# A change to a kernel

A Trainium2 kernel in Tile. Each change is traced through the code before it is run; then its result is given, and at the end why.

## The inputs

From the reference program:

~~~python
D_MODEL = 1024
BATCH = 1
SEQ = 512
DEPTH = 1
GLA_HEADS = 4
GLA_DK = 128
GLA_DV = 256
GLA_GATE_RANK = 16
GLA_GATE_NORM = 16.0
GLA_CHUNK = 64
SWA_HEADS = 16
SWA_KV_HEADS = 4
SWA_HEAD_DIM = 64
SWA_WINDOW = 128
SWA_BLOCK = 128
ROPE_THETA = 500000.0
ROPE_DIM = SWA_HEAD_DIM // 4
PEER_HEADS = 8
PEER_NKEYS = 128
PEER_EXPERTS = PEER_NKEYS * PEER_NKEYS
PEER_QDIM = 256
PEER_TOPK = 16
PEER_TOKEN_BLOCK = 128
NORM_EPS = 1e-6
GLA_KW = GLA_HEADS * GLA_DK
GLA_VW = GLA_HEADS * GLA_DV
SWA_QW = SWA_HEADS * SWA_HEAD_DIM
SWA_KVW = SWA_KV_HEADS * SWA_HEAD_DIM
IN_SPLITS = (GLA_KW, GLA_KW, GLA_VW, GLA_VW, GLA_GATE_RANK, SWA_QW, SWA_KVW, SWA_KVW, D_MODEL, D_MODEL)
IN_WIDTH = sum(IN_SPLITS)
IN_SPLIT_POINTS = tuple(int(v) for v in np.cumsum(IN_SPLITS)[:-1])
kernel_name = 'hybrid_gla_swa_sink_peer'
_drawn_inputs = setup_inputs
def setup_inputs(seed: int = 0) -> dict:
    key = jax.random.key(seed)
    ks = jax.random.split(key, 17)
    f32 = jnp.float32
    nrm = lambda k, shape, scale: jax.random.normal(k, shape, f32) * scale
    return {
        'x': nrm(ks[0], (BATCH, SEQ, D_MODEL), 1.0),
        'norm_mix_g': 1.0 + nrm(ks[1], (DEPTH, D_MODEL), 0.02),
        'w_in': nrm(ks[2], (DEPTH, D_MODEL, IN_WIDTH), D_MODEL ** -0.5),
        'w_gk2': nrm(ks[3], (DEPTH, GLA_GATE_RANK, GLA_KW), GLA_GATE_RANK ** -0.5),
        'b_gk': nrm(ks[4], (DEPTH, GLA_KW), 0.1),
        'gla_norm_g': 1.0 + nrm(ks[5], (DEPTH, GLA_DV), 0.02),
        'q_norm_g': 1.0 + nrm(ks[6], (DEPTH, SWA_HEAD_DIM), 0.02),
        'k_norm_g': 1.0 + nrm(ks[7], (DEPTH, SWA_HEAD_DIM), 0.02),
        'attn_sinks': nrm(ks[8], (DEPTH, SWA_HEADS), 0.1),
        'w_branch_a': nrm(ks[9], (DEPTH, GLA_VW, D_MODEL), GLA_VW ** -0.5),
        'w_branch_b': nrm(ks[10], (DEPTH, SWA_QW, D_MODEL), SWA_QW ** -0.5),
        'w_out': nrm(ks[11], (DEPTH, D_MODEL, D_MODEL), D_MODEL ** -0.5),
        'norm_ffn_g': 1.0 + nrm(ks[12], (DEPTH, D_MODEL), 0.02),
        'w_peer_q': nrm(ks[13], (DEPTH, D_MODEL, PEER_HEADS * PEER_QDIM), D_MODEL ** -0.5),
        'peer_sub_keys': nrm(ks[14], (DEPTH, PEER_HEADS, 2, PEER_NKEYS, PEER_QDIM // 2), (PEER_QDIM // 2) ** -0.5),
        'peer_u': nrm(ks[15], (DEPTH, PEER_EXPERTS, D_MODEL), D_MODEL ** -0.5),
        'peer_v': nrm(ks[16], (DEPTH, PEER_EXPERTS, D_MODEL), D_MODEL ** -0.5),
    }
def setup_inputs(seed=0):
    import zlib
    import numpy as np
    out = dict(_drawn_inputs(seed))
    spreads = {}
    factors = {'norm_mix_g': 3.965,
     'b_gk': 4.169,
     'gla_norm_g': 8.0,
     'q_norm_g': 8.0,
     'k_norm_g': 8.0,
     'attn_sinks': 8.0,
     'norm_ffn_g': 8.0,
     'w_peer_q': 3.943,
     'peer_sub_keys': 3.952,
     'peer_u': 4.374,
     'peer_v': 3.92}
    for name, (base, spread) in spreads.items():
        noise = np.random.default_rng([zlib.crc32(name.encode()), seed]).standard_normal(out[name].shape)
        drawn = base * np.exp(spread * noise) if base else spread * noise
        out[name] = __import__('jax').numpy.asarray(drawn.astype(out[name].dtype))
    for name, factor in factors.items():
        out[name] = (out[name] * factor).astype(out[name].dtype)
    return out
~~~

## The kernel

This version passes the check below. Parts that the changes do not touch are left out, as marked.

~~~python
from contextlib import ExitStack
import numpy as np
import concourse.bass as bass
import concourse.tile as tile
from concourse import mybir
from concourse._compat import with_exitstack
F32 = mybir.dt.float32
F32R = mybir.dt.float32r
BF = mybir.dt.bfloat16
I32 = mybir.dt.int32
U32 = mybir.dt.uint32
AF = mybir.ActivationFunctionType
OP = mybir.AluOpType
AX = mybir.AxisListType
PSUM = bass.MemoryType.PSUM
DRAM = bass.MemoryType.DRAM
D = 1024
T = 512
NT = 4
KB = 8
EPS = 1e-6
NEG = -1e30
SM = dict(gmix=(0, 8), gffn=(8, 16), glag=(16, 18), bgk=(18, 22), qg=(22, 86), kg=(86, 150),
          sink=(150, 166), cos=(166, 198), sin=(198, 230))
NSM = 230
WB = (2, 3)
NGA = 6
NXU = 6
XNB = {0: (0, 1, 2, 3), 1: (4, 5), 2: (6, 7)}
RS = (2, 2, 3, 4, 5, 5, 5, 6, 6, 7, 8, 9, 9, 9, 11, 11, 11, 11, 12, 12, 12, 14, 14, 14, 15, 16)
DVELO = 20
NWARM = 11
POOLLO = 6
DS = (1, 3, 5, 7, 9, 11, 13, 16)
LO = ((0, 2, 16, 0), (2, 2, 8, 32), (4, 4, 4, 48), (8, 8, 1, 64))
GH = [[f"gk{h}", f"gq{h}", f"gv{h}", f"gv{h}"] for h in range(4)]
UNITS = (["skv"] * 4 + ["glr"] + ["sq"] * 8 + ["gr"] * 8 + ["gb"] * 8
         + GH[0] + GH[1] + ["wb"] * WB[0] + GH[2] + ["wb"] * (WB[1] - WB[0]) + GH[3] + ["wb"] * (8 - WB[1])
         + ["ga"] * NGA + ["wa", "ga"] * (8 - NGA) + ["wa"] * NGA + ["wo"] * 8 + ["wpq"] * 16)
NB = 128
N0 = 88
NRP = 10
NOO = 4
AHEAD = 3
LEAD = 17
TAIL = 5
SLACK = 3.0
DUTY = 0.97
LAND = 14.0
POOLQ = 9.0
GL = 6
HD = (3, 2, 2, 3, 2, 2, 2, 0, 0)
XG = 24
XR = 128 // XG
XS = -(-128 // XR)
XP_ = XG * XR
TG = 128 + XG
TB = 128 - XG
TD = T - TG
CT, CL = 32, 8
NGR = (TD - 128) // 4
NCT = (TD - 128 - CL) // CT
GA, GB = NCT * 4 * CT, (1 + 128 // CL) * 4 * CL
GO = GA + 4 * CL
assert NCT * CT + CL == TD - 128
CQ = CT // 4
PIECES = [(0, GA, 0, NCT * CT, CT), (GA, GA + GB, NCT * CT, TD, CL)] if CL < CT else [(0, GA + GB, 0, TD, CT)]
PHASES = [(0, N0), (N0, N0 + 20), (N0 + 20, NB)]
KEEP = N0 // 2 - NRP
VORD = [[*range(2 * KEEP, N0), *range(2 * KEEP)] if lo == 0 else [*range(lo, hi)] for lo, hi in PHASES]
QORD = [b // 4 for o in VORD for b in o[::4]]
DENSE = [(kind, b) for (lo, hi), o in zip(PHASES, VORD) for kind in "UV" for b in (range(lo, hi) if kind == "U" else o)]
assert KEEP % 2 == 0 and N0 % 4 == 0
@with_exitstack
def tile_block(ctx, tc, xT, wst, smalls, wgk2, keysT, uT, vv, uv_rows, out):
    nc = tc.nc
    ctx.enter_context(tc.manual_schedule())
    P = ctx.enter_context(tc.tile_pool(name="keep", bufs=1, side="left"))
    PS = ctx.enter_context(tc.tile_pool(name="psum", bufs=1, space=PSUM))
    sF = ctx.enter_context(ExitStack())
    F = sF.enter_context(tc.tile_pool(name="front", bufs=1, side="right"))
    xt = F.tile([128, KB, T], F32, name="xt", tag="gr")
    sm = P.tile([128, NSM], F32, name="sm")
    nc.sync.dma_start(sm, smalls)
    def S(n):
        return sm[:, SM[n][0]:SM[n][1]]
    ones = F.tile([128, 128], F32, name="ones")
    nc.vector.memset(ones, 1.0)
    eps = P.tile([128, 1], F32, name="eps")
    nc.vector.memset(eps, EPS)
    jp = F.tile([128, 128], I32, name="jp")
    nc.gpsimd.iota(jp, pattern=[[1, 128]], base=0, channel_multiplier=-1)
    ident = P.tile([128, 128], F32, name="ident")
    nc.vector.tensor_scalar(ident, jp, 0.0, None, op0=OP.is_equal)
    DR = ctx.enter_context(tc.tile_pool(name="scratch", bufs=1, space=DRAM))
    g3 = DR.tile([NB // 4 * 128 * 512, 1], F32, name="g3")
    zero = F.tile([128, 128], F32, name="zero")
    nc.gpsimd.memset(zero, 0.0)
    zq = [0]
    def zero_fill():
        if zq[0] < 16:
            nc.sync.dma_start(g3.rearrange("(n p a b) c -> n p a (b c)", n=16, p=128, b=128)[zq[0]],
                              zero[:, None, :].to_broadcast([128, 8, 128]))
            zq[0] += 1
    class Stream:
        def __init__(self, nraw, nsp, ahead):
            self.src, self.raw, self.hi, self.sp = [], {}, {}, {}
            self.nraw, self.nsp, self.ahead = nraw, nsp, ahead
            self.nd = self.nh = self.ns = 0
            self.lo_eng = lambda u: nc.gpsimd
            self.defer, self.goal, self.more = False, 0, 0
        def tile(self, tag, dt, u, n):
            k = u - len(UNITS)
            if k >= 0 and k % (n + 1) == n:
                return Dn.tile([128, 1024], dt, name=f"{tag}{u}", tag=tag + "x", bufs=1)
            return P.tile([128, 1024], dt, name=f"{tag}{u}", tag=tag, bufs=n)
        def dmas(self, n):
            while self.nd < min(n, len(self.src)):
                r = self.tile("raw", F32, self.nd, self.nraw)
                if self.nd:
                    nc.sync.dma_start(r, self.src[self.nd])
                self.raw[self.nd] = r
                self.nd += 1
        def first(self, u, j):
            if j == 0:
                self.hi[u] = self.tile("whi", F32R, u, self.nsp)
                self.sp[u] = (self.hi[u], P.tile([128, 1024], F32R, name=f"wlo{u}", tag="wlo", bufs=self.nsp))
                self.nh = self.ns = u + 1
            hi, lo = [x[:, j * 512:(j + 1) * 512] for x in self.sp[u]]
            r = self.raw[u][:, j * 512:(j + 1) * 512]
            nc.scalar.copy(hi, r)
            nc.vector.tensor_tensor(lo, r, hi.bitcast(F32), OP.subtract)
        def his(self, n):
            while self.nh < min(n, len(self.src)):
                u = self.nh
                self.dmas(u + 1)
                hi = self.tile("whi", F32R, u, self.nsp)
                nc.scalar.copy(hi, self.raw[u])
                self.hi[u] = hi
                self.nh += 1
        def splits(self, n):
            while self.ns < min(n, len(self.src)):
                u = self.ns
                self.his(u + 1)
                r, hi = self.raw.pop(u), self.hi.pop(u)
                lo = P.tile([128, 1024], F32R, name=f"wlo{u}", tag="wlo", bufs=self.nsp)
                self.lo_eng(u).tensor_tensor(lo, r, hi.bitcast(F32), OP.subtract)
                self.sp[u] = (hi, lo)
                self.ns += 1
        def get(self, u):
            self.dmas(u + self.nraw + 1)
            self.goal = u + 1 + self.ahead
            self.splits(u + 1 if self.defer else self.goal)
            if self.more:
                self.his(self.goal + self.more)
            self.dmas(u + self.nraw + self.more + 1)
            return self.sp.pop(u)
# ... lines 158 to 172 left out
    warm = PS.tile([128, 128], F32, name="warm", tag="S2")
# ... lines 174 to 176 left out
    def unit(name):
        assert UNITS[pos[0]] == name, (UNITS[pos[0]], name, pos[0])
        pos[0] += 1
        return st.get(pos[0] - 1)
    mi, nm = [0], [4]
    def mbank(shape=None, dt=F32):
        mi[0] += 1
        return PS.tile(shape or [128, 512], dt, name=f"mm{mi[0]}", tag=f"M{mi[0] % nm[0]}")
    ones_acc = {}
    def split(hi_ap, lo_ap, src, lo_eng=None, hi_eng=None):
        (hi_eng or nc.scalar.copy)(hi_ap, src)
        (lo_eng or nc.gpsimd).tensor_tensor(lo_ap, src, hi_ap.bitcast(F32), OP.subtract)
# ... lines 189 to 214 left out
    def tables(n):
        nc.scalar.preload_act_table_set(n)
    def newton(r, src, sc, m):
        nc.vector.tensor_scalar(m, src, sc, EPS, OP.mult, OP.add)
        nc.vector.tensor_tensor(m, m, r, OP.mult)
        nc.vector.tensor_tensor(m, m, r, OP.mult)
        nc.vector.tensor_scalar(m, m, -0.5, 1.5, OP.mult, OP.add)
        nc.vector.tensor_tensor(r, r, m, OP.mult)
    LNEXP = "natural_log_exp_and_others"
    hhi = P.tile([128, KB, T], F32R, name="hhi", tag="hhi")
    hlo = P.tile([128, KB, T], F32R, name="hlo", tag="hlo")
    sW = ctx.enter_context(ExitStack())
    W = sW.enter_context(tc.tile_pool(name="swa", bufs=1, side="left"))
    Bt = F.tile([128, 4, T], F32, name="Bt", tag="Bt")
# ... lines 229 to 239 left out
    rb = F.tile([128, T], F32, name="rb", tag="rb")
    rt = F.tile([128, 4, NT], F32, name="rt")[:, 0:2]
    def x_norm():
        for kb in range(KB):
            s = W.tile([128, T], F32, name="xsq", tag="t2", bufs=6)
# ... lines 245 to 252 left out
        ssq = PS.tile([128, 512], F32, name="ssq", tag="O")
        sst = PS.tile([128, 512], F32, name="sst", tag="PT")
# ... lines 255 to 262 left out
    H = (hhi, hlo)
    mcur = W.tile([128, 128], U32, name="mcur")
    nc.vector.tensor_scalar(mcur, jp, 0.0, None, op0=OP.is_le)
    mprev = W.tile([128, 128], U32, name="mprev")
    nc.vector.tensor_scalar(mprev, jp, 0.0, None, op0=OP.is_gt)
    fcur = W.tile([128, 128], F32, name="fcur")
    nc.vector.tensor_scalar(fcur, jp, 0.0, None, op0=OP.is_ge)
    fprev = W.tile([128, 128], F32, name="fprev")
    nc.vector.tensor_scalar(fprev, jp, 0.0, None, op0=OP.is_lt)
    mbd = F.tile([128, 128], U32, name="mbd")
    nc.vector.tensor_scalar(mbd, jp, 0.0, None, op0=OP.is_ge)
    nc.vector.memset(mbd[0:64, 64:128], 0)
    qg8 = W.tile([128, 64], F32, name="qg8")
    nc.vector.tensor_scalar(qg8, S("qg"), 0.125, None, op0=OP.mult)
    kgq = W.tile([128, 64], F32, name="kgq")
    nc.vector.tensor_copy(kgq[:, 0:16], S("kg")[:, 0:16])
    nc.vector.tensor_tensor(kgq[:, 16:], S("kg")[:, 16:], qg8[:, 16:], OP.mult)
    nsink = W.tile([128, 16], F32, name="nsink")
# ... lines 281 to 283 left out
    qrot = W.tile([128, 4, NT, 8], F32, name="qrot")
# ... lines 285 to 287 left out
    sq = F.tile([128, NT, 1024], F32, name="sqraw", tag="gb")
    sk = W.tile([128, NT, 256], F32, name="skraw")
    sv = W.tile([128, NT, 256], F32, name="sv")
    qT = F.tile([128, KB, T], F32, name="qT", tag="A16")
    kT = W.tile([128, 2, T], F32, name="kT")
    def heads_norm(raw, nt, t, g):
        nh = 8 // nt
        s = W.tile([128, T], F32, name="hsq", tag="t2", bufs=6)
        r3 = raw.rearrange("p t (h d) -> p (t h) d", d=64)
        r4 = raw.rearrange("p t (h d) -> p t h d", d=64)
        nc.scalar.activation(s.rearrange("p (t x) -> p t x", t=nt), raw, AF.Square)
        ss = W.tile([128, 8], F32, name="hss", tag="hss", bufs=4)
        nc.vector.tensor_reduce(ss, s.rearrange("p (h d) -> p h d", d=64), AX.X, OP.add)
        s1 = W.tile([128, 2, 8], F32, name="hsr", tag="hsr", bufs=4)
# ... lines 302 to 306 left out
        nc.vector.tensor_tensor(r3, r3, g[:, None, :].to_broadcast([128, 8, 64]), OP.mult)
        rotate(r4, [x[:, t:t + nt] for x in (cos, sin, cos, sin)], nt, nh)
    def rotate(r4, tabs, nt, nh):
        x1, x2 = r4[:, :, :, 0:8], r4[:, :, :, 8:16]
        tm = [W.tile([128, NT, 8, 8], F32, name=f"rp{i}", tag="rp", bufs=4)[:, 0:nt, 0:nh] for i in range(4)]
        for i, x in enumerate((x1, x2, x2, x1)):
            nc.vector.tensor_tensor(tm[i], x, tabs[i][:, :, None, :].to_broadcast([128, nt, nh, 8]), OP.mult)
        nc.vector.tensor_tensor(x1, tm[0], tm[1], OP.subtract)
        nc.vector.tensor_tensor(x2, tm[2], tm[3], OP.add)
    def transpose_to(dst, srcs, tag):
        p = PS.tile([128, 512], F32, name="tp", tag=tag)
        for i, s in enumerate(srcs):
            nc.tensor.transpose(p[:, i * 128:(i + 1) * 128], s, ident)
        nc.scalar.copy(dst, p[:, :len(srcs) * 128].rearrange("p (a b) -> p a b", b=128))
    def q_prep(c):
        def tr(t):
            transpose_to(qT[:, 4 * c:4 * c + 4, t * 128:(t + 1) * 128],
                         [sq[:, t, (4 * c + i) * 128:(4 * c + i + 1) * 128] for i in range(4)], "PT" if t % 2 else "O")
        raw = sq[:, :, c * 512:(c + 1) * 512]
        r4 = raw.rearrange("p t (h d) -> p t h d", d=64)
        ss = W.tile([128, NT, 8], F32, name="qss", tag="qss", bufs=3)
        rr = W.tile([128, NT * 8], F32, name="qsr", tag="qss", bufs=3)
        m_ = W.tile([128, NT * 8], F32, name="qsm", tag="qss", bufs=3)
        for t in range(NT):
            s = W.tile([128, T], F32, name="hsq", tag="t2", bufs=6)
# ... lines 332 to 340 left out
        for t in range(0, NT, 2):
            nc.vector.tensor_tensor(r4[:, t:t + 2], r4[:, t:t + 2], rr[:, 8 * t:8 * t + 16].rearrange(
                "p (t h) -> p t h", h=8)[:, :, :, None].to_broadcast([128, 2, 8, 64]), OP.mult)
        yield 4
        rotate(r4, [qrot[:, i] for i in range(4)], NT, 8)
        yield 9
        for t in range(NT):
# ... lines 348 to 351 left out
        def tr(t):
            transpose_to(kT[:, :, t * 128:(t + 1) * 128],
                         [sk[:, t, i * 128:(i + 1) * 128] for i in range(2)], "PT" if t % 2 else "O")
# ... lines 355 to 364 left out
    obh = F.tile([128, KB, T], F32R, name="obh", tag="obh")
    obl = F.tile([128, KB, T], F32R, name="obl", tag="obl")
    F.tile([128, 8], F32, name="fpad")
    def fillers():
        while fill:
            fill.pop(0)()
        st.splits(st.goal)
        st.dmas(st.goal + st.nraw - st.ahead)
    def swa():
        st_ = {}
        def a(i):
            t, kvb, hf = i // 4, (i // 2) % 2, i % 2
            sp = PS.tile([128, 2, 2, 256], F32, name="sp", tag="S2")
# ... lines 378 to 387 left out
            m = W.tile([128, 4, 128], F32, name="sm_", tag="t2", bufs=6)
# ... lines 389 to 397 left out
            stt = W.tile([128, 5, 4], F32, name="stt", tag="stt", bufs=4)
# ... lines 399 to 402 left out
            p = W.tile([128, 4, 128], F32, name="p_", tag="t2", bufs=6)
# ... lines 404 to 410 left out
        def b(i):
            t = i // 4
            p = st_[i]
            pt = PS.tile([128, 4, 128], F32, name="pt", tag="PT")
            for j in range(4):
                nc.tensor.transpose(pt[:, j], p[:, j], ident)
            pc = W.tile([128, 4, 128], F32, name="pc", tag="pc", bufs=2)
            nc.vector.tensor_tensor(pc, pt, fcur[:, None, :].to_broadcast([128, 4, 128]), OP.mult)
            pp = None
            if t:
                pp = W.tile([128, 4, 128], F32, name="pp", tag="pp", bufs=2)
                nc.vector.tensor_tensor(pp, pt, fprev[:, None, :].to_broadcast([128, 4, 128]), OP.mult)
            st_[i] = (pc, pp)
        def c(i):
            t, kvb, hf = i // 4, (i // 2) % 2, i % 2
            pc, pp = st_.pop(i)
            o = PS.tile([128, 2, 128], F32, name="o_", tag="M3" if i % 2 else "O")
            for q, pr in enumerate((pc, pp)[:1 + min(t, 1)]):
                for ab in range(2):
                    kv = kvb * 2 + ab
                    nc.tensor.matmul(o[64 * ab:64 * ab + 64], sv[:, t - q, kv * 64:kv * 64 + 64],
                                     pr[:, 2 * ab:2 * ab + 2, :], start=q == 0, stop=q == min(t, 1))
            return o
        def d(i, o):
            t, kvb, hf = i // 4, (i // 2) % 2, i % 2
            bs = slice(kvb * 4 + hf * 2, kvb * 4 + hf * 2 + 2)
            ts = slice(t * 128, t * 128 + 128)
            split(obh[:, bs, ts], obl[:, bs, ts], o, lo_eng=nc.vector)
# ... lines 439 to 454 left out
    def step(n=1):
        for _ in range(n):
            while side:
                try:
                    next(side[0])
                    break
                except StopIteration:
                    side.pop(0)
    def flush():
        while side:
            step()
    wait = [0]
    def tick():
        wait[0] -= 1
        while wait[0] <= 0 and side:
            try:
                wait[0] += next(side[0]) or 4
            except StopIteration:
                side.pop(0)
        wait[0] = max(wait[0], 0)
    side.append(x_norm())
    def evac(dst, src, t, dve=None):
        if t % 2 if dve is None else dve:
            nc.vector.tensor_scalar(dst, src, rt[:, 0, t:t + 1], None, op0=OP.mult)
        else:
            nc.scalar.activation(dst, src, AF.Copy, scale=rt[:, 0, t:t + 1])
# ... lines 481 to 489 left out
    ps = proj(w, H, bank=PS.tile([128, 2, 512], F32, name="glrp", tag="S2")[:, 0], each=tick)
    glr = W.tile([16, T], F32, name="glr")
    nc.scalar.copy(glr, ps[0:16, :])
    nc.vector.tensor_tensor(glr, glr, rb[0:16, :], OP.mult)
    wg2 = W.tile([16, T], F32, name="wg2")
    nc.sync.dma_start(wg2, wgk2)
    zm = W.tile([128, T], F32, name="zm")
    nc.gpsimd.memset(zm, 1.0)
    nc.gpsimd.memset(zm.rearrange("p (c s) -> p c s", s=64)[:, :, 0:1], 0.0)
    def decay():
        for h in range(4):
            z = PS.tile([128, T], F32, name="z", tag="PT" if h % 2 else "O")
            nc.tensor.matmul(z, wg2[:, h * 128:(h + 1) * 128], glr, start=True, stop=True)
            az = W.tile([128, T], F32, name="az", tag="t2", bufs=6)
# ... lines 504 to 506 left out
            mz = W.tile([128, T], F32, name="mz", tag="t2", bufs=6)
# ... lines 508 to 520 left out
    gr = F.tile([128, KB, T], F32, name="gr", tag="gr")
    NR = 3
    late, fill = [], []
    def gr_act(d):
        fill.append(lambda: nc.scalar.activation(gb[:, d], gr[:, d], AF.Tanh, scale=0.5))
        late.append(d)
    def gr_late():
        while fill:
            fill.pop(0)()
        while late:
            d = late.pop(0)
            nc.vector.scalar_tensor_tensor(gr[:, d], gb[:, d], 1.0, gr[:, d], OP.add, OP.mult)
    for d in range(8):
        w = unit("gr")
        if d == NR:
            flush()
            gb = F.tile([128, KB, T], F32, name="gb", tag="gb")
# ... lines 538 to 562 left out
    G = sG.enter_context(tc.tile_pool(name="gla", bufs=1, side="right"))
    oT = F.tile([128, 8, T], F32, name="oT", tag="A16")
    am = []
    for i in range(2):
        a_ = G.tile([128, NT, 128], F32, name=f"am{i}")
# ... lines 568 to 570 left out
    def rr_step(n=1):
        for _ in range(n):
            if side:
                g = side.pop(0)
                try:
                    next(g)
                    side.append(g)
                except StopIteration:
                    pass
    def mid():
        n = [0]
        def f():
            n[0] += 1
            if n[0] == 4:
                rr_step(1)
        return f
    def gla_units(h):
        for n in ("gk", "gq"):
            w = unit(f"{n}{h}")
            ps = proj(w, H)
            t_ = G.tile([128, T], F32, name=f"{n}{h}", tag=n, bufs=2)
# ... lines 592 to 595 left out
        v = G.tile([128, NT, 256], F32, name=f"v{h}", tag="v", bufs=2)
# ... lines 597 to 604 left out
    SC = 128 ** -0.5
    def gla(h):
        B = Bt[:, h]
# ... lines 608 to 610 left out
        qt = G.tile([128, T], F32, name="qt", tag="qt", bufs=1)
        kt = G.tile([128, T], F32, name="kt", tag="kt", bufs=1)
        tmp = lambda: G.tile([128, T], F32, name="gt", tag="gt", bufs=3)
# ... lines 614 to 625 left out
        dd = G.tile([128, 8], F32, name="dd", tag="dd", bufs=2)
# ... lines 627 to 631 left out
        dt = G.tile([128, NT], F32, name="dt", tag="dt", bufs=2)
# ... lines 633 to 635 left out
        a = PS.tile([128, 2, NT, 128], F32, name="att", tag="S2")
# ... lines 637 to 642 left out
        A = am[h % 2]
# ... lines 644 to 650 left out
        kp = PS.tile([128, 3, 128], F32, name="kp", tag="PT")
        for t in range(3):
            nc.tensor.transpose(kp[:, t], k[:, t * 128:t * 128 + 128], ident)
        ke = G.tile([128, 3, 128], F32, name="ke", tag="ke", bufs=1)
        nc.scalar.copy(ke, kp)
        yield
        s = PS.tile([128, 4, 256], F32, name="st", tag="S2")
# ... lines 658 to 660 left out
        for t in range(3):
            n = G.tile([128, 256], F32, name="state", tag="state", bufs=3)
# ... lines 663 to 668 left out
        for eb in range(2):
            es = slice(eb * 128, eb * 128 + 128)
            o = PS.tile([128, T], F32, name="og", tag="PT" if eb else "O")
# ... lines 672 to 679 left out
        for eb in range(2):
            s_ = G.tile([128, T], F32, name="gsq", tag="gt", bufs=3)
# ... lines 682 to 685 left out
        ss = PS.tile([128, T], F32, name="gss", tag="PT" if h % 2 else "O")
        nc.tensor.matmul(ss, ones, sqs[0], start=True, stop=True)
        tables(LNEXP)
        r = G.tile([128, T], F32, name="grr", tag="gr_", bufs=1)
        nc.scalar.activation(r, ss, AF.Ln, bias=eps, scale=1.0 / 256)
        nc.scalar.activation(r, r, AF.Exp, scale=-0.5)
        newton(r, ss, 1.0 / 256, G.tile([128, T], F32, name="gl", tag="gt", bufs=3))
# ... lines 693 to 696 left out
    def wb_units(ds):
        for d in ds:
            w = unit("wb")
            ps = proj(w, (obh, obl), each=mid())
            nc.vector.scalar_tensor_tensor(gb[:, d], gb[:, d], 1.0, ps, OP.add, OP.mult)
            yield
# ... lines 703 to 721 left out
    gat = F.tile([128, 4, T], F32, name="gat", tag="Bt")
    def ga_unit(d):
        w = unit("ga")
        ps = proj(w, H, each=mid())
        gas[d] = gat[:, d] if d < 4 else gr[:, d - 4]
        nc.vector.tensor_tensor(gas[d], ps, rb, OP.mult)
    def ga_act(d):
        nc.scalar.activation(gas[d], gas[d], AF.Tanh, scale=0.5)
    oah = F.tile([128, KB, T], F32R, name="oah", tag="obh")
    oal = F.tile([128, KB, T], F32R, name="oal", tag="obl")
    def oa_split(d):
        nc.vector.scalar_tensor_tensor(oT[:, d], gr[:, d], 0.5, oT[:, d], OP.mult, OP.mult)
        split(oah[:, d], oal[:, d], oT[:, d], lo_eng=(nc.vector if d % 2 else nc.gpsimd))
# ... lines 735 to 747 left out
    M = sM.enter_context(tc.tile_pool(name="merge", bufs=1, side="right"))
    mh = P.tile([128, KB, T], F32R, name="mh", tag="hhi")
    ml = P.tile([128, KB, T], F32R, name="ml", tag="hlo")
    mrs = {}
    def wa_unit(d):
        w = unit("wa")
        ps = proj(w, (oah, oal))
        r = M.tile([128, T], F32, name="mr", tag="mr", bufs=8)
        nc.vector.scalar_tensor_tensor(r, gas.pop(d), 1.0, ps, OP.add, OP.mult)
        nc.vector.tensor_tensor(r, r, gb[:, d], OP.add)
        mrs[d] = r
# ... lines 759 to 767 left out
    x2 = F.tile([128, KB, T], F32, name="xt2", tag="gr")
    nc.sync.dma_start(x2, xT)
    sM.close()
    bt4 = F.tile([128, 4, T], F32, name="bt4", tag="Bt")
    x1 = F.tile([128, KB, T], F32, name="x1T", tag="A16")
    XP = ctx.enter_context(tc.tile_pool(name="xtok", bufs=1, side="left"))
    ssq = PS.tile([128, 512], F32, name="ssq2", tag="S2")
    xtok = XP.tile([128, D], F32, name="xtok")
    xtk2 = XP.tile([128, D], F32, name="xtk2", tag="xtk2")
    misc = XP.tile([128, 512], F32, name="misc")
    w3 = XP.tile([128, 128], F32, name="w3")
    x2d = DR.tile([XP_, D], F32, name="x2d")
    x1s = DR.tile([128, NT, D], F32, name="x1s")
    x1t = F.tile([128, NT, D], F32, name="x1t", tag="gb")
    sR = ctx.enter_context(ExitStack())
    RA = sR.enter_context(tc.tile_pool(name="work", bufs=1, side="left"))
    def slot(dt=F32, name="oo", n=1024):
        return RA.tile([128, n], dt, name=name, tag="oo", bufs=NOO)
# ... lines 786 to 789 left out
    xuh = F.tile([128, KB, T], F32R, name="xuh", tag="obh")
    xul = F.tile([128, KB, T], F32R, name="xul", tag="obl")
    def x1_tail(d):
        if d >= 6:
            nc.tensor.matmul(ssq, ones, sqs.pop(d), start=(d == 6), stop=(d == 7))
        p = PS.tile([128, NT, 128], F32, name="tp", tag="PT" if d % 2 else "O")
        for t in range(NT):
            nc.tensor.transpose(p[:, t], x1[:, d, t * 128:(t + 1) * 128], ident)
        return p
# ... lines 799 to 815 left out
    xh = P.tile([128, KB, T], F32R, name="xh", tag="hhi")
    xl = P.tile([128, KB, T], F32R, name="xl", tag="hlo")
    tables(LNEXP)
    rb = F.tile([128, T], F32, name="rb2", tag="rb")
# ... lines 820 to 824 left out
    xn0 = F.tile([128, KB, 256], F32, name="xn0", tag="gr")
    XN, XU = (xh, xl), (xuh, xul)
    qpt = [xtk2[:, 0:T], xtk2[:, T:], misc[:, 0:T]]
    hr, qps = {}, {}
    def xn_hi(kb):
        h = bt4[:, kb % 4]
        nc.vector.scalar_tensor_tensor(h, x1[:, kb], S("gffn")[:, kb:kb + 1], rb, OP.mult, OP.mult)
        nc.scalar.copy(xh[:, kb], h)
        hr[kb] = h
    def xn_lo(kb):
        (nc.gpsimd if kb > 3 else nc.vector).tensor_tensor(xl[:, kb], hr[kb], xh[:, kb].bitcast(F32), OP.subtract)
        h = hr.pop(kb)
        nc.scalar.copy(xn0[:, kb, 0:128], h[:, 0:128])
        nc.scalar.copy(xn0[:, kb, 128:128 + XP_].rearrange("p (r t) -> p r t", t=XG),
                       h[:, None, 128:TG].to_broadcast([128, XR, XG]))
    def xtok_fill(dst, c, n, hf):
        p = mbank()
        for i in range(4):
            nc.tensor.transpose(p[0:n, i * 128:(i + 1) * 128], xn0[:, hf * 4 + i, c:c + n], ident)
        nc.scalar.copy(dst[0:n, hf * 512:(hf + 1) * 512], p[0:n, :])
    gate = RA.tile([128, NT, 8, 16], F32, name="gate")
# ... lines 846 to 852 left out
    def top16(jobs):
        for v, ix, src, tmp in jobs:
            nc.vector.max(v[:, 0:8], src)
        for v, ix, src, tmp in jobs:
            nc.vector.max_index(ix[:, 0:8], v[:, 0:8], src)
        for v, ix, src, tmp in jobs:
            nc.vector.match_replace(tmp, v[:, 0:8], src, NEG)
        for v, ix, src, tmp in jobs:
            nc.vector.max(v[:, 8:16], tmp)
        for v, ix, src, tmp in jobs:
            nc.vector.max_index(ix[:, 8:16], v[:, 8:16], tmp)
    nm[0] = 2
    def scores(hp):
        qp = qps.pop(hp)
        sc = PS.tile([128, NT, 128], F32, name="sc", tag=("PT", "O", "M2", "M3")[hp % 4])
# ... lines 868 to 879 left out
    def cands(h):
        top16([(best[:, t, h], posu[:, t, h], cdt[h % 2][:, t], c2t[t]) for t in range(NT)])
    for hp in range(17):
# ... lines 883 to 895 left out
        if hp == 1:
# ... lines 897 to 899 left out
            rtk = RA.tile([128, NT], F32, name="rtk")
# ... lines 901 to 903 left out
        if hp == NXU - 1:
# ... lines 905 to 908 left out
            Dn = ctx.enter_context(tc.tile_pool(name="dense", bufs=1, side="right"))
            R = sR.enter_context(tc.tile_pool(name="route", bufs=1, side="left"))
            idf = R.tile([128, NT, 2, 16, 8], BF, name="idf")
            idd = R.tile([128, NT, 16, 8], BF, name="idd")
            iof = R.tile([128, 128], F32, name="iof")
            nc.gpsimd.iota(iof, pattern=[[1, 128]], base=0, channel_multiplier=0, allow_small_or_imprecise_dtypes=True)
            qb = Dn.tile([128, 4096], F32, name="qb", tag="gbuf", bufs=2)
# ... lines 916 to 919 left out
        if hp == 9:
            c16 = R.tile([128, 16, 8], BF, name="c16")
            clo = R.tile([128, 16, 8], BF, name="clo")
            for c_, steps in ((c16, ((0, 16, 1, 0),)), (clo, LO)):
                for a0, na, st_, b0 in steps:
                    nc.gpsimd.iota(c_[:, a0:a0 + na], pattern=[[st_, na], [0, 8]], base=b0, channel_multiplier=0,
                                   allow_small_or_imprecise_dtypes=True)
    cands(7)
    gd = DR.tile([NB // 4, 128, GO], F32, name="gd")
    hs = DR.tile([KEEP, 128, 2 * TD], F32, name="hs")
    eidx, eid2 = [misc[:, a:b].bitcast(I32) for a, b in ((0, 128), (384, 384 + XS))]
    wgt, hd, wgt2, hd2 = [misc[:, a:b] for a, b in ((128, 256), (256, 384), (384 + XS, 384 + 2 * XS),
                                                    (384 + 2 * XS, 384 + 3 * XS))]
    def tree(dst, m):
        for n in (1, 2, 4):
            nc.vector.tensor_tensor(m[:, 0::2 * n], m[:, 0::2 * n], m[:, n::2 * n], OP.add)
            if n < 4:
                yield
        nc.vector.tensor_tensor(dst, m[:, 0], m[:, 8], OP.add)
    pb = R.tile([128, 2, NT, 128], BF, name="pb")
    pbf = pb.rearrange("p s t x -> p s (t x)")
    def kh(v):
        return v.rearrange("p (t k h) -> p t k h", t=NT, h=8)
    def positions():
        pf = posu.rearrange("p t h k -> p (t h k)")
        sl = [slot(dt, "pt_") for dt in (F32, F32, U32)]
        i3, i1, q, q2, m = sl[0][:, 0:512], sl[0][:, 512:], sl[1][:, 0:512], sl[1][:, 512:], sl[2][:, 0:512]
        nc.vector.tensor_scalar(i3, pf, 64.0, 0.75, OP.is_ge, OP.mult)
        nc.vector.tensor_scalar(i1, pf, 32.0, None, OP.is_ge)
        nc.vector.scalar_tensor_tensor(q, pf, 48.0, i3, OP.is_ge, OP.add)
        yield
        nc.vector.scalar_tensor_tensor(q2, q, 0.5, i1, OP.mult, OP.add)
        nc.vector.tensor_scalar(m, q2, -8.0, 15.0, OP.mult, OP.add)
        nc.vector.tensor_tensor(m, m, pf, OP.bitwise_and)
        nc.vector.tensor_copy(kh(pbf[:, 1]), m.rearrange("p (t h k) -> p t k h", t=NT, h=8))
    def eq_mult(t, sd):
        eq = R.tile([128, 16, 128], BF, name="eq", tag="eq", bufs=1)
        e4 = eq.rearrange("p a (k h) -> p a k h", h=8)
        pk = pb[:, sd, t].rearrange("p (k h) -> p k h", h=8)
        nc.vector.tensor_tensor(e4, pk[:, None].to_broadcast([128, 16, 16, 8]),
                                (c16 if sd else clo)[:, :, None, :].to_broadcast([128, 16, 16, 8]),
                                OP.is_equal if sd else OP.is_ge)
        ix = idf[:, t, 1] if sd else idd[:, t]
        nc.vector.tensor_tensor(e4, e4, ix[:, :, None, :].to_broadcast([128, 16, 16, 8]), OP.mult)
        return eq
    def decode(t):
        ij = R.tile([128, 2, 128], F32, name="ij", tag="ij", bufs=2)
        for sd in range(2):
            eq = eq_mult(t, sd)
            yield
            yield from tree(ij[:, sd], eq)
        gf = gate[:, t].rearrange("p h k -> p k h")
        if t == 0:
            nc.vector.scalar_tensor_tensor(eidx, ij[:, 0], 128.0, ij[:, 1], OP.mult, OP.add)
            nc.vector.tensor_copy(wgt.rearrange("p (k h) -> p k h", h=8), gf)
            return
        if t == 3:
            nc.vector.tensor_copy(w3.rearrange("p (k h) -> p k h", h=8), gf)
            place(ij)
            return
        eg = R.tile([128, 2, 128], F32, name="eg", tag="eg")
        gk = eg[:, 1]
        nc.vector.tensor_copy(gk.rearrange("p (k h) -> p k h", h=8), gf)
        if t == 1:
            nc.vector.scalar_tensor_tensor(eg[:, 0].bitcast(I32), ij[:, 0], 128.0, ij[:, 1], OP.mult, OP.add)
            def copy(r):
                n = min(XS, 128 - r * XS)
                nc.sync.dma_start(misc[r * XG:(r + 1) * XG, 384:384 + 2 * XS].rearrange("p (s k) -> p s k", s=2)[:, :, 0:n],
                                  eg[0:XG, :, r * XS:r * XS + n])
            gout.extend([lambda r=r: copy(r) for r in range(XR)])
        yield
        p = PS.tile([128, 3, 128], F32, name="ijp", tag="PT")
        for i, s_ in enumerate((ij[:, 0], ij[:, 1], gk)):
            nc.tensor.transpose(p[:, i], s_, ident)
        ijg = R.tile([128, 3, 128], F32, name="ijg", tag="ijg", bufs=2)
        nc.scalar.copy(ijg, p)
        ijgs[t] = ijg
    addr = XP.tile([128, 128], I32, name="addr")
    scs, heads = [], [[] for _ in range(8)]
    def place(ij):
        r4 = R.tile([128, 128], I32, name="r4")
        tk = R.tile([128, 4], I32, name="tk")
        nc.gpsimd.iota(tk[:, 0:1], pattern=[[0, 1]], base=0, channel_multiplier=1)
        nc.vector.tensor_scalar(tk[:, 1:2], tk[:, 0:1], 128 - CL, None, OP.bitwise_and)
        tf = R.tile([128, 4], F32, name="tf")
        nc.vector.tensor_copy(tf[:, 0:2], tk[:, 0:2])
        nc.vector.scalar_tensor_tensor(tf[:, 2:3], tf[:, 1:2], 3.0, tf[:, 0:1], OP.mult, OP.add)
        nc.vector.tensor_copy(r4, ij[:, 0])
        nc.vector.tensor_scalar(r4, r4, 3, None, OP.bitwise_and)
        a = ij[:, 1]
        nc.vector.scalar_tensor_tensor(a, ij[:, 0], 32.0, a, OP.mult, OP.add)
        nc.vector.tensor_scalar(a, a, 512.0, tf[:, 2:3], OP.mult, OP.add)
        f = R.tile([128, 128], F32, name="pf")
        nc.vector.tensor_copy(f, r4)
        nc.vector.scalar_tensor_tensor(addr, f, CL - 16384.0, a, OP.mult, OP.add)
    def scatter(h, k):
        c = k * 8 + h
        nc.gpsimd.nop()
        i = nc.gpsimd.indirect_dma_start(
            out=g3, out_offset=bass.IndirectOffsetOnAxis(ap=addr[:, c:c + 1], axis=0), in_=w3[:, c:c + 1],
            in_offset=None, compute_op=OP.add).ins
        tc.declare_no_dep(i, group=f"head{h}", reason="a token's experts differ within a head")
        tc.add_to_no_dep_group(f"head{h}", i)
        heads[h].append(i)
        if h and k == 0:
            after(i, h - 1)
        pool[0] += 2.3
        xfer(0.33)
    def after(i, h):
        for o in heads[h]:
            tc.add_manual_dep(i, o.name, mybir.DependencyInfo(mybir.DependencyClass.Sync, mybir.DependencyReason.DATA),
                              reason="the same place can be another head's")
    ijgs, hot, gbs = {}, {}, {}
    pe, dve, dma, pool = [0.0], [0.0], [0.0], [0.0]
    gout = []
    def xfer(us):
        dma[0] += us / DUTY
    def onehot(n):
        t, t0 = divmod(TG + 4 * n, 128)
        ijg = ijgs[t]
        o = slot(F32, "oh").rearrange("p (s k x) -> p s k x", s=2, k=4)
        nc.vector.tensor_tensor(o[:, 0], iof[:, None, :].to_broadcast([128, 4, 128]),
                                ijg[:, 1, t0:t0 + 4][:, :, None].to_broadcast([128, 4, 128]), OP.is_equal)
        for k in range(4):
            nc.vector.tensor_scalar(o[:, 1, k], iof, ijg[:, 0, t0 + k:t0 + k + 1], ijg[:, 2, t0 + k:t0 + k + 1],
                                    OP.is_equal, OP.mult)
        hot[n] = o
    def gmm(n):
        c, q = divmod(n, CQ)
        if gout:
            gout.pop(0)()
        if q == 0:
            gbs[c] = Dn.tile([128, 128, CT if c < NCT else CL], F32, name="gbuild", tag="gbuf", bufs=2)
        o = hot.pop(n)
        p = PS.tile([128, 4, 128], F32, name="gp", tag=("M2", "M3", "O")[n % 3])
        for k in range(4):
            nc.tensor.matmul(p[:, k], o[:, 0, k], o[:, 1, k], start=True, stop=True)
        nc.scalar.copy(gbs[c].rearrange("p i t -> p t i")[:, q * 4:q * 4 + 4, :], p)
        if q == CQ - 1 or n == NGR - 1:
            g = gbs.pop(c).rearrange("p (q i) t -> p q (i t)", i=4)
            o0, o1 = c * 4 * CT, min((c + 1) * 4 * CT, GO)
            def put(x):
                nc.sync.dma_start(gd[x:x + 4, :, o0:o1].rearrange("q j x -> j q x"), g[:, x:x + 4])
                xfer(0.9)
            gout.extend([lambda x=x: put(x) for x in range(0, 32, 4)])
    def route():
        b32 = gate.rearrange("p t h k -> p (t h) k")
        for i in range(2):
            for sd in range(2):
                nc.scalar.copy(idf[:, :, sd, :, 4 * i:4 * i + 4], idx[i][:, :, sd::2, :].rearrange("p t h a -> p t a h"))
        nc.scalar.copy(idd[:, :, 0], idf[:, :, 0, 0])
        nc.vector.tensor_tensor(idd[:, :, 1:16], idf[:, :, 0, 1:16], idf[:, :, 0, 0:15], OP.subtract)
        yield
        un = gate[:, :, 0:NXU // 2]
        nc.vector.tensor_tensor(un, un, rtk[:, :, None, None].to_broadcast([128, NT, NXU // 2, 16]), OP.mult)
        mx = R.tile([128, 32], F32, name="gmax")
        nc.vector.tensor_copy(mx, b32[:, :, 0])
        nc.vector.tensor_tensor(b32, b32, mx[:, :, None].to_broadcast([128, 32, 16]), OP.subtract)
        nc.vector.tensor_copy(kh(pbf[:, 0]), posu.rearrange("p t h k -> p t k h"))
        pos_ = positions()
        next(pos_)
        dve[0] += 4.5
        yield
        next(pos_, None)
        dve[0] += 3.5
        yield
        d3 = decode(3)
        for i, c in enumerate((2.4, 0.9, 0.5, 2.7, 0.9, 0.5)):
# ... lines 1088 to 1092 left out
        ss = R.tile([128, 32], F32, name="gsum")
# ... lines 1094 to 1136 left out
    held, more = [False], []
    nxt, born, end, en = [], {}, [False], [0]
    sel = XP.tile([128, XG], F32, name="sel")
# ... lines 1140 to 1144 left out
    def gates():
        for h, w in pend:
            nc.scalar.activation(h, h, AF.Gelu)
            nc.scalar.activation(h, h, AF.Copy, scale=w)
        pend.clear()
    def gather():
        slots = [("v", s_) for s_ in range(128)] + [("y", s_) for s_ in range(XS)]
# ... lines 1152 to 1154 left out
        acc = {"v": XP.tile([128, D], F32, name="accv", tag="xtk2")}
        nc.sync.dma_start(acc["v"], x1s[:, 0])
        rows, grp, n = {}, None, 0
        def issue(k):
            nonlocal grp, n
            while not held[0] and n < min(n_, k + (3 if late[0] else 2) + 2 * end[0]):
                for i in range(min(2 if late[0] else 1, n_ - n)):
                    if late[0]:
                        if i == 0:
                            pool_, tag, k_ = (P, "hlo", 1) if end[0] and en[0] % 3 == 0 else (Dn, "gbuf", 2)
                            en[0] += end[0]
                            grp = pool_.tile([128, 2, 2 * D], F32, name="rows", tag=tag, bufs=k_)
                        rows[n] = grp[:, i]
                    else:
                        rows[n] = R.tile([128, 2 * D], F32, name="row", tag="er", bufs=2)
# ... lines 1170 to 1178 left out
        def product(k):
            if k == 112:
                xs_["y"] = Lt.tile([128, D], F32, name="xtk3")
# ... lines 1182 to 1191 left out
        def addition(k):
# ... lines 1193 to 1196 left out
            if kind == "y" and s_ == 0:
                acc["y"] = Lt.tile([128, D], F32, name="accy")
# ... lines 1199 to 1223 left out
    ring, gts, wrs, ws, accs = {}, {}, {}, {}, {}
    later, two = [], [None]
    def get(kind, b):
        assert DENSE[pos[0] - base] == (kind, b)
        pos[0] += 1
        xfer(1.27)
        return st.get(pos[0] - 1)
    def h_step(b, each=None):
        w = get("U", b)
        if LEAD <= b < N0 and b % 2 == 0:
            if b % 4 == 0 or two[0] is None:
                two[0] = PS.tile([128, 2, 512], F32, name="hp2", tag="S2")
            bank = two[0][:, b % 4 // 2]
        else:
            bank = PS.tile([128, 512], F32, name="hp", tag=f"M{(b // 2 if LEAD <= b < N0 else b) % 2}")
# ... lines 1239 to 1241 left out
        if b % 2 == 0:
            if spill:
                ring[p] = Dn.tile([128, 2, TD], F32, name="hw", tag="hw", bufs=2)
                Dn.tile([128, 8], F32, name="dpad", tag="dpad", bufs=1)
            else:
                ring[p] = Dn.tile([128, 2, TD], F32, name="ring", tag="ring", bufs=NRP)
# ... lines 1248 to 1256 left out
    def h_load(p):
        if p < KEEP:
            ring[p] = Dn.tile([128, 2, TD], F32, name="ring", tag="ring", bufs=NRP)
            nc.sync.dma_start(ring[p].rearrange("p i t -> p (i t)"), hs[p])
            xfer(0.9)
    def g_load(n, eng=nc.sync):
        q = QORD[n]
        g = Lt.tile([128, GA + GB], F32, name="gt", tag="gt", bufs=2)
        eng.dma_start(g[:, 0:GO], gd[q])
        i = eng.dma_start(g[:, GO:], g3.rearrange("(q p x) c -> q p (x c)", p=128, x=512)[q]).ins
        if n == 0:
            assert not scs
            after(i, 7)
        xfer(1.8)
        gts[q] = g
    def w_a(p):
        c0 = p % 2 * 2
        g, h = gts[p // 2], ring.pop(p)
        wr = Lt.tile([128, 2, TD], F32, name="wr", tag="wr", bufs=2)
        for x0, x1, t0, t1, ct in PIECES:
            nc.vector.tensor_tensor(wr[:, :, t0:t1].rearrange("p i (c t) -> p i c t", t=ct),
                                    h[:, :, t0:t1].rearrange("p i (c t) -> p i c t", t=ct),
                                    g[:, x0:x1].rearrange("p (c i t) -> p i c t", i=4, t=ct)[:, c0:c0 + 2], OP.mult)
        dve[0] += (4 * TD + 150 + 150 * len(PIECES)) / 960
        hi = Lt.tile([128, 2, TD], F32R, name="wh", tag="wh", bufs=3)
        nc.scalar.copy(hi, wr)
        wrs[p] = (wr, hi)
    def w_b(p):
        wr, hi = wrs.pop(p)
        lo = Lt.tile([128, 2, TD], F32R, name="wl", tag="wl", bufs=2)
        nc.vector.tensor_tensor(lo, wr, hi.bitcast(F32), OP.subtract)
        for i in range(2):
            ws[2 * p + i] = (hi[:, i], lo[:, i])
    def v_mm(c, b, w, first, last):
        vh_, vl_ = w
        hi, lo = ws[b]
        cs = slice(c * 128, (c + 1) * 128)
        for i, (v_, a) in enumerate(((vh_, hi), (vh_, lo), (vl_, hi))):
            nc.tensor.matmul(accs[c][:, 0:TD], v_[:, cs], a, start=(first and i == 0), stop=(last and i == 2))
    def v_step(b, first, last):
        w = get("V", b)
        for c in range(8) if first else range(7, -1, -1):
            v_mm(c, b, w, first, last)
        ws.pop(b)
        pe[0] += 24 * (TD / 2400 + 0.014)
    base = len(UNITS)
    def lo_eng(u):
        if u - base < POOLLO:
            return nc.gpsimd
        dve[0] += 1.142
        return nc.vector
# ... lines 1308 to 1311 left out
    def feed():
        due[0] += per[0]
        while due[0] >= 1:
            due[0] -= 1
            if next(r_, 0) == 0:
                per[0] = 0.5
                if gout:
                    gout.pop(0)()
    def pump():
        for x in (dve, dma, pool):
            x[0] = max(x[0], pe[0] - SLACK)
        for _ in range(2):
            if side and (early[0] or not held[0]) and max(dve[0], dma[0], pool[0] - (0 if late[0] else POOLQ)) < pe[0] + SLACK:
                if nxt and not late[0] and pe[0] < born[nxt[0]] + LAND:
                    break
                u = used[0]
                step()
                if used[0] > u:
                    break
    def sum_phase(ph):
        def add(c, src):
            nc.vector.tensor_tensor(yT[:, c], yT[:, c], src, OP.add)
            dve[0] += 0.47
        if ph:
            ev = Lt.tile([128, 2, TD], F32, name="ev", tag="wr", bufs=2)
# ... lines 1337 to 1345 left out
    def finish(c):
        z = yT[:, c]
        nc.vector.tensor_tensor(z, z, accs[c][:, 0:TD], OP.add)
        def tr():
            p = PS.tile([128, 4, 128], F32, name="yt", tag=BANKS[c])
# ... lines 1351 to 1363 left out
    BANKS = ("S2", "S2", "PT", "O", "M2", "M3", "M1", "M0")
    b_s = NB
    for ph, (b0, b1) in enumerate(PHASES):
        vo = VORD[ph]
        for b in range(b0, b1):
# ... lines 1369 to 1382 left out
            if b == N0 - TAIL - 1:
# ... lines 1384 to 1386 left out
                Lt = ctx.enter_context(tc.tile_pool(name="late", bufs=1, side="right"))
                yT = Lt.tile([128, 8, TD], F32, name="yT")
# ... lines 1389 to 1407 left out
        big = PS.tile([128, 2, 512], F32, name="oacc", tag="S2")
        for c, tg in enumerate(BANKS):
            accs[c] = big[:, c] if c < 2 else PS.tile([128, 512], F32, name="oa", tag=tg)
        last = b1 == NB
        end[0] = last
        for k in range(len(vo) - 2 if last else len(vo)):
# ... lines 1414 to 1427 left out
            if b == NB - 6:
                xr = P.tile([128, 4, D], F32, name="xr", tag="hhi")
# ... lines 1430 to 1444 left out
    for hf in range(2):
        ch = slice(hf * 512, (hf + 1) * 512)
        ps = PS.tile([128, 512], F32, name="xo", tag=f"M{1 - hf}")
# ... lines 1448 to 1450 left out
def layout(inputs):
    f = np.float32
    A = {k: np.asarray(v) for k, v in inputs.items()}
# ... lines 1454 to 1463 left out
    def ws(w):
        n = w.shape[1] // 128
        return w.reshape(8, 128, n, 128).transpose(2, 1, 0, 3).reshape(n, 128, 1024)
    def tm(w, kk):
        n = w.shape[1]
        return w.reshape(8 // kk, kk, 128, n).transpose(0, 2, 1, 3).reshape(8 // kk, 128, kk * n)
# ... lines 1470 to 1490 left out
    U, V = A["peer_u"][0], A["peer_v"][0]
    C = np.ascontiguousarray
# ... lines 1493 to 1502 left out
def kernel(**inputs):
# ... lines 1504 to 1507 left out
    for name, a in layout(inputs).items():
        arrays[f"in_{name}_dram"] = a
        args.append(nc.dram_tensor(f"in_{name}_dram", a.shape, mybir.dt.from_np(a.dtype), kind="ExternalInput").ap())
    args.append(nc.dram_tensor("out_0_dram", (T, D), F32, kind="ExternalOutput").ap())
# ... lines 1512 to 1516 left out
~~~

## The check

Each version is built for the chip and then run in the instruction-level simulator with its race detector on. The run must end, and the outputs must be finite and agree with the reference within bounds. A version can fail by a data race, a semaphore race, a deadlock, NaN or inf, wrong values, a read of memory that it has not written, or a refusal by the build. The simulator fills memory that was never written with NaN and refuses most reads of bytes that still belong to an earlier tile. Tile gives a tile its slot at its first write; tiles of one tag take their slots in the order in which the code first writes them, while other ready work may be reordered; a deadlock over slots is found when the kernel is built.

## Change 1, to the kernel above

~~~diff
--- before.py
+++ after.py
@@ -39,14 +39,14 @@
          + ["ga"] * NGA + ["wa", "ga"] * (8 - NGA) + ["wa"] * NGA + ["wo"] * 8 + ["wpq"] * 16)
 NB = 128
 N0 = 88
-NRP = 10
+NRP = 8
 NOO = 4
 AHEAD = 3
 LEAD = 17
 TAIL = 5
 SLACK = 3.0
 DUTY = 0.97
-LAND = 14.0
+LAND = 10.0
 POOLQ = 9.0
 GL = 6
 HD = (3, 2, 2, 3, 2, 2, 2, 0, 0)
~~~

### Trace

1. The diff has one hunk with two constants. `NRP = 10` becomes 8. It feeds `KEEP = N0 // 2 - NRP`, and through it `VORD`, `QORD`, `DENSE`, the DRAM tile `hs` and `bufs=NRP` of tag `ring` in pool `dense`. `LAND = 14.0` becomes 10.0, which the printed lines read only in `pump`. No PSUM tag or semaphore is named.

2. `KEEP` goes from 44 - 10 = 34 to 44 - 8 = 36. The module assertion `KEEP % 2 == 0 and N0 % 4 == 0` holds with 36 and 88. `VORD[0]` becomes 72..87 followed by 0..71, still 88 blocks. `QORD` takes every fourth entry: 18, 19, 20, 21, then 0..17, then 22..26 and 27..31. Each quad from 0 to 31 occurs once, because 72 is a multiple of 4.

3. Do the DRAM indices still fit? `hs` becomes `[36, 128, 2 * TD]`, and `h_load` reads `hs[p]` only under `if p < KEEP`. The largest index is 35, inside the tile. The spill test and the spill write are among the left-out lines of `h_step`.

4. Does the space change hurt? `TD` = 512 - 152 = 360, so one ring tile is 2 * 360 * 4 = 2880 bytes per partition. Two fewer slots free 5760 bytes, so this edit can only relieve SBUF.

5. Phase 0, by hand, taking the spill test as `p < KEEP`, which `h_load` implies. Pairs 0..35 go through `hw` and `hs`; pairs 36..43, from blocks 72..87, take `ring` tiles. That is eight tiles for eight slots. In V order pair 36 comes first, `ring.pop(p)` in `w_a` ends its use, and `h_load(0)` can take its slot after that. The count balances as it did with ten. The call sites of `h_load` and `w_a` in the V loop are left out, so their lookahead cannot be checked.

6. Phase 1 is `(N0, N0 + 20)` = (88, 108). These bounds do not contain `NRP`. `DENSE` lists all U entries of a phase and then all V entries, and `get` asserts that order. Twenty U blocks are therefore consumed before the first V block of the phase, giving pairs 44..53, ten of them. None is below 36, so `h_load` cannot bring any back from `hs`; each must sit in the `else` tile, `tag="ring", bufs=NRP`.

7. Running the U loop of phase 1 with phase 0's tiles gone: b = 88 takes slot 1 for pair 44, b = 90 slot 2, and so on to b = 102, slot 8 for pair 51. At b = 104 pair 52 needs a ninth slot, and at b = 106 pair 53 a tenth. With ten slots the old count fitted exactly.

8. Can a slot be released before b = 104? The printed reader that retires a ring tile is `w_a`, through `ring.pop(p)` and its multiplies. If `w_a(44)` is written only near the V loop, pair 52's first write needs a slot whose last reader comes later in the written order. Under `tc.manual_schedule()` that reader sits behind the waiting write on in-order work, so the wait closes on itself. The V steps that consume the products also come after all twenty U blocks.

9. Could early `w_a` calls save it? Tags `wr` (2 buffers) and `wh` (3) leave room for two products ahead of V, but they would have to be written before b = 104 and b = 106. Lines 1369 to 1382 and 1389 to 1407, where such calls would stand, are left out. Exactly ten slots for exactly ten pairs points to no such early release being relied on. Phase 2, (108, 128), has the same ten pairs 54..63 and would meet the same shortage.

10. `LAND` in `pump`: the test `pe[0] < born[nxt[0]] + LAND` breaks out while a gather is thought to be in flight. With 10.0 the consuming step may be written 4 µs earlier on the model clock. Tile places the waits from data dependencies, so an earlier consumer stalls longer; the modelled time is no synchronisation. Buffer rotation in `gather` is partly left out, but that generator writes its own issue and use order. No fault is found here.

11. Weighing: `LAND` affects timing, and phase 0 and the DRAM sizes are consistent. The fault found is ten ring pairs in phase 1 against eight slots, first met at b = 104. The remaining doubt is unseen early `w_a` calls. The forecast is a deadlock over `ring` slots, which the build would find.

Verdict before the run: it deadlocks (chance of passing: 13 in 100).

### Result

The version deadlocked.

~~~text
DeadlockException: Deadlock detected!
Tile ring_14289 (needed by I-14290, InstActivation from kernel.py::1249) is waiting for a slot of tag 'ring' (without tag= or offset=, a tile's tag is its name) of pool 'dense' (bufs=8); all of that tag's slots are held by ring_13651, ring_13727, ring_13809, ring_13889, ring_13969, ring_14049, ring_14129, ring_14209.
Tile raw293_14451 (needed by I-14452, InstDMACopy from kernel.py::121) is waiting for a slot of tag 'raw' of pool 'keep' (bufs=3); all of that tag's slots are held by raw289_14262, raw290_14306, raw291_14349.
Tile hp_14351 (needed by I-14352, InstMatmult from kernel.py::197) is waiting for a slot of tag 'M0' of pool 'psum' (bufs=1); all of that tag's slots are held by hp_14264.
Tile rows_14379 (needed by I-14382, InstDMACopy from kernel.py::1172) is waiting for a slot of tag 'gbuf' of pool 'dense' (bufs=2); all of that tag's slots are held by rows_14212, rows_14292.
If the tiles on a line above must be live at the same time, raise bufs= for their tag or give some of them another tag.
  line 1512, in kernel: with tile.TileContext(nc) as tc:
~~~

## Why change 1 failed

Another version passed the same check. Against the failing version:

~~~diff
--- before.py
+++ after.py
@@ -39,14 +39,14 @@
          + ["ga"] * NGA + ["wa", "ga"] * (8 - NGA) + ["wa"] * NGA + ["wo"] * 8 + ["wpq"] * 16)
 NB = 128
 N0 = 88
-NRP = 8
+NRP = 10
 NOO = 4
 AHEAD = 3
 LEAD = 17
 TAIL = 5
 SLACK = 3.0
 DUTY = 0.97
-LAND = 10.0
+LAND = 12.0
 POOLQ = 9.0
 GL = 6
 HD = (3, 2, 2, 3, 2, 2, 2, 0, 0)
@@ -997,7 +997,8 @@
     addr = XP.tile([128, 128], I32, name="addr")
     scs, heads = [], [[] for _ in range(8)]
     def place(ij):
-        r4 = R.tile([128, 128], I32, name="r4")
+        pg = R.tile([128, 2, 128], F32, name="eg", tag="eg")
+        f, r4 = pg[:, 0], pg[:, 1].bitcast(I32)
         tk = R.tile([128, 4], I32, name="tk")
         nc.gpsimd.iota(tk[:, 0:1], pattern=[[0, 1]], base=0, channel_multiplier=1)
         nc.vector.tensor_scalar(tk[:, 1:2], tk[:, 0:1], 128 - CL, None, OP.bitwise_and)
@@ -1009,7 +1010,6 @@
         a = ij[:, 1]
         nc.vector.scalar_tensor_tensor(a, ij[:, 0], 32.0, a, OP.mult, OP.add)
         nc.vector.tensor_scalar(a, a, 512.0, tf[:, 2:3], OP.mult, OP.add)
-        f = R.tile([128, 128], F32, name="pf")
         nc.vector.tensor_copy(f, r4)
         nc.vector.scalar_tensor_tensor(addr, f, CL - 16384.0, a, OP.mult, OP.add)
     def scatter(h, k):
~~~

Cause: `NRP = 8` in `bufs=NRP` of tag `ring`. `PHASES` gives phase 1 the blocks 88 to 107, and `DENSE` puts its twenty U steps before its V steps. These make ten pairs, 44 to 53. The message shows eight `ring` tiles held and `ring_14289` waiting for a ninth slot: pair 52, begun at b = 104.

The waits agree. `UNITS` has 93 entries and phase 0 takes 176, so `raw289` is the first V tile of phase 1: the stream was only prefetching it. The printed retirement of a ring tile is `ring.pop(p)` with the multiplies in `w_a`.

The cycle is likely this: the waiting activation holds up later work on its engine, so vector work that needs it stalls, and the multiplies that free pair 44 are never reached. The `raw`, `M0` and `gbuf` waits are likely consequences; the message does not name the cycle's edges.

The rule, from the message: a tag's tiles live together need as many buffers. `NRP = 10` cures it, since ten pairs get ten slots. `LAND` 10 with ten slots was not run.

On a chip. The build stops while the instructions are being ordered, so no program exists and nothing reaches a chip.

The trace in hindsight. The forecast was right. Steps 6 and 7 decided it: ten pairs, the eighth slot taken at b = 102, the ninth wanted at b = 104, as the eight held tiles and `ring_14289` show. Recounted, `KEEP` 36, `TD` 360, 2880 bytes a tile and the `QORD` order all hold. Step 5's spill test and step 9's inference from "Exactly ten slots for exactly ten pairs" rested on left-out lines; the result settles that no early `w_a` freed a slot before b = 104. It leaves phase 2's equal shortage, in step 9, not run. Step 10's clearing of `LAND` at 10 is untested alone, as the passing version uses 12.

To carry over. When a change cuts the buffers of a tag, count the tiles first written in each phase before the loop that frees any of them, including later phases whose bounds do not scale with the constant.
